# A change to a kernel

A Trainium2 kernel in Tile. Each change is traced through the code before it is run; then its result is given, and at the end why.

## The inputs

From the reference program:

~~~python
D_MODEL = 1024
BATCH = 1
SEQ = 1024
DEPTH = 1
N_MIXERS = 2
EPS = 1e-6
PLE_DIM = 256
SSD_EXPAND = 2
SSD_D_INNER = SSD_EXPAND * D_MODEL
SSD_HEAD_DIM = 64
SSD_N_HEADS = SSD_D_INNER // SSD_HEAD_DIM
SSD_N_GROUPS = 4
SSD_D_STATE = 128
SSD_CONV = 4
SSD_CHUNK = 128
SSD_CONV_DIM = SSD_D_INNER + 2 * SSD_N_GROUPS * SSD_D_STATE
SSD_IN_DIM = SSD_D_INNER + SSD_CONV_DIM + SSD_N_HEADS
SB_HEAD_DIM = 128
SB_N_HEADS = D_MODEL // SB_HEAD_DIM
SB_Q_BLOCK = 128
MOE_GROUPS = 8
MOE_EXPERTS_PER_GROUP = 8
MOE_EXPERTS = MOE_GROUPS * MOE_EXPERTS_PER_GROUP
MOE_TOP_K = 2
MOE_D_FF = 512
MOE_ROW_BLOCK = 128
N_SSD_LAYERS = (DEPTH + N_MIXERS - 1) // N_MIXERS
N_SB_LAYERS = DEPTH // N_MIXERS
kernel_name = "hybrid_ssd_stickbreaking_hmoe"
~~~

The reference program's inputs, by name, type and shape:

~~~text
x: float32 [1, 1024, 1024]
p: float32 [1, 1, 1024, 256]
ssd_norm: float32 [1, 1024]
ssd_w_in: float32 [1, 1024, 5152]
ssd_conv_w: float32 [1, 4, 3072]
ssd_conv_b: float32 [1, 3072]
ssd_dt_bias: float32 [1, 32]
ssd_a_log: float32 [1, 32]
ssd_d: float32 [1, 32]
ssd_gnorm: float32 [1, 2048]
ssd_w_out: float32 [1, 2048, 1024]
sb_norm: float32 [0, 1024]
sb_w_qkv: float32 [0, 1024, 3072]
sb_w_o: float32 [0, 1024, 1024]
moe_norm: float32 [1, 1024]
moe_w_rg: float32 [1, 1024, 8]
moe_b_rg: float32 [1, 8]
moe_w_re: float32 [1, 1024, 64]
moe_b_re: float32 [1, 64]
moe_w_gate: float32 [1, 64, 1024, 512]
moe_w_up: float32 [1, 64, 1024, 512]
moe_w_down: float32 [1, 64, 512, 1024]
ple_norm: float32 [1, 1024]
ple_w_gate: float32 [1, 1024, 1024]
ple_b_gate: float32 [1, 1024]
ple_w_proj: float32 [1, 256, 1024]
final_norm: float32 [1024]
~~~

## The kernel

This version passes the check below.

~~~python
import math
from contextlib import ExitStack
import concourse.bass as bass
import concourse.tile as tile
from concourse import mybir
F32 = mybir.dt.float32
F32R = mybir.dt.float32r
BF = mybir.dt.bfloat16
I32 = mybir.dt.int32
U32 = mybir.dt.uint32
AF = mybir.ActivationFunctionType
OP = mybir.AluOpType
PSUM = bass.MemoryType.PSUM
DRAM = bass.MemoryType.DRAM
T, D = 1024, 1024
DI, NH, HD, NG, NS, Q = 2048, 32, 64, 4, 128, 128
NCH = T // Q
KD = D // 128
HT, HC = T // 2, NCH // 2
EPS = 1e-6
NE, NGR, EPG, FF = 64, 8, 8, 512
CAP, GCAP = 64, 256
PD = 256
NOROW = 1.0e6
RING = 7
def bcast_rows(ap, n, off, width, extra=None):
    return bass.AP(tensor=ap.tensor, offset=ap.offset + off, ap=[[0, n]] + (extra or []) + [[1, width]])
def r_(ap):
    return ap.bitcast(F32)
class K:
    def __init__(self, tc, a, out):
        self.tc, self.nc, self.a, self.out = tc, tc.nc, a, out
        self.ctx = ExitStack()
    def pool(self, name, bufs=1, space=None, stack=None, **kw):
        if space is not None:
            kw["space"] = space
        return (stack or self.ctx).enter_context(self.tc.tile_pool(name=name, bufs=bufs, **kw))
    def rsqrt(self, out, ssq, n, tmp):
        nc = self.nc
        a, s, r = tmp
        nc.vector.tensor_scalar(a, ssq, 1.0 / n, EPS, op0=OP.mult, op1=OP.add)
        nc.scalar.activation(s, a, AF.Sqrt)
        nc.vector.reciprocal(r, s)
        nc.vector.tensor_mul(s, r, r)
        nc.vector.tensor_mul(s, s, a)
        nc.vector.tensor_scalar(s, s, -0.5, 1.5, op0=OP.mult, op1=OP.add)
        nc.vector.tensor_mul(out, r, s)
    def split(self, dst_h, dst_l, src):
        self.nc.scalar.activation(dst_h, src, AF.Copy)
        self.nc.vector.tensor_sub(dst_l, src, r_(dst_h))
    def consts(self):
        nc = self.nc
        c = self.c = self.pool("consts")
        jp = c.tile([128, 128], F32, name="jp")
        nc.gpsimd.iota(jp, pattern=[[1, 128]], base=0, channel_multiplier=-1,
                       allow_small_or_imprecise_dtypes=True)
        self.ident = c.tile([128, 128], F32, name="ident")
        nc.vector.tensor_scalar(self.ident, jp, 0.0, None, op0=OP.is_equal)
        self.tri = c.tile([128, 128], F32, name="tri")
        nc.vector.tensor_scalar(self.tri, jp, 0.0, None, op0=OP.is_ge)
        self.jp = jp
        self.ones = c.tile([128, 1], F32, name="ones")
        nc.vector.memset(self.ones, 1.0)
        self.iota = c.tile([128, 512], F32, name="iota")
        nc.gpsimd.iota(self.iota, pattern=[[1, 512]], base=0, channel_multiplier=0,
                       allow_small_or_imprecise_dtypes=True)
        self.tris = c.tile([128, 128], BF, name="tris")
        nc.vector.tensor_scalar(self.tris, jp, 0.0, None, op0=OP.is_gt)
        self.onesb = c.tile([128, 128], BF, name="onesb")
        nc.vector.memset(self.onesb, 1.0)
        self.flag = c.tile([1, 4], I32, name="flag")
        self.gd = c.tile([128, 8, NE], F32, name="gd")
    def ssd(self, st):
        nc, tc, a = self.nc, self.tc, self.a
        self.yn = self.pool("yn_d", space=DRAM).tile([DI, T], F32, name="yn")
        acd = self.pool("ac_d", space=DRAM).tile([NH, T], F32, name="acd")
        kw = dict(stack=st, reuse_waits="tile")
        vec = self.pool("vec", **kw)
        convw = vec.tile([128, 24, 4], F32, name="convw")
        convb = vec.tile([128, 24], F32, name="convb")
        gn = vec.tile([128, 16], F32, name="gn")
        dsk = vec.tile([128, 16], F32, name="dsk")
        db = vec.tile([128, NH], F32, name="db")
        al = vec.tile([128, NH], F32, name="al")
        wd = vec.tile([128, KD, NH], F32, name="wd")
        wdh = vec.tile([128, KD, NH], F32R, name="wdh")
        wdl = vec.tile([128, KD, NH], F32R, name="wdl")
        g_bc = vec.tile([128, D], F32, name="g_bc")
        carry = vec.tile([128, 24, 3], F32, name="carry")
        stc = [vec.tile([128, 8, HD], F32, name=f"stc{g}") for g in range(NG)]
        wk = self.pool("wk", 2, **kw)
        xbcp = self.pool("xbc", 14, **kw)
        zp = self.pool("zp", 8, **kw)
        rawp = self.pool("raw", 3, **kw)
        wraw = self.pool("wraw", 3, **kw)
        wsp = self.pool("wsp", 2, **kw)
        xTp = self.pool("xT", 1, **kw)
        w_in = a["w_in"].rearrange("(k p) c -> p k c", p=128)
        nc.sync.dma_start(g_bc, bcast_rows(a["ssd_norm"], 128, 0, D))
        def small_loads():
            nc.sync.dma_start(wd, w_in[:, :, 2 * DI + 1024:2 * DI + 1024 + NH])
            for t_, n in ((convw, "convw"), (convb, "convb"), (gn, "gnorm"), (dsk, "dskip")):
                nc.scalar.dma_start(t_, a[n])
            nc.scalar.dma_start(db, bcast_rows(a["dt_bias"], 128, 0, NH))
            nc.scalar.dma_start(al, bcast_rows(a["a_log"], 128, 0, NH))
            nc.scalar.activation(al, al, AF.Exp)
            self.split(wdh, wdl, wd)
        def x_half(hf):
            xh = xTp.tile([128, KD, HT], F32R, name="xh")
            xl = xTp.tile([128, KD, HT], F32R, name="xl")
            for i in range(HC):
                t = hf * HC + i
                xt = wk.tile([128, D], F32, name="ac")
                nc.sync.dma_start(xt, a["x"][t * 128:(t + 1) * 128, :])
                xs = wk.tile([128, D], F32, name="ec")
                ss = wk.tile([128, 1], F32, name="ss")
                nc.scalar.activation(xs, xt, AF.Square, accum_out=ss)
                rs = wk.tile([128, 1], F32, name="rs1")
                self.rsqrt(rs, ss, D, [wk.tile([128, 1], F32, name=f"tm{n}") for n in range(3)])
                nc.vector.scalar_tensor_tensor(xs, xt, rs, g_bc, op0=OP.mult, op1=OP.mult)
                ts = slice(i * 128, (i + 1) * 128)
                for k0 in range(0, KD, 4):
                    pt = self.ps_tp.tile([128, 4, 128], F32, name="tp")
                    for k in range(4):
                        nc.tensor.transpose(pt[:, k], xs[:, (k0 + k) * 128:(k0 + k + 1) * 128], self.ident)
                    self.split(xh[:, k0:k0 + 4, ts], xl[:, k0:k0 + 4, ts], pt)
            return xh, xl
        def mm3(ps, wh, wl, x):
            for k in range(KD):
                nc.tensor.matmul(ps, lhsT=wh[:, k], rhs=x[0][:, k], start=(k == 0), stop=False)
                nc.tensor.matmul(ps, lhsT=wh[:, k], rhs=x[1][:, k], start=False, stop=False)
                nc.tensor.matmul(ps, lhsT=wl[:, k], rhs=x[0][:, k], start=False, stop=(k == KD - 1))
        def step_sizes(hf, x):
            dT = wk.tile([NH, HT], F32, name="dT", bufs=1)
            ps = self.ps_mm.tile([128, 512], F32, name="mm")
            mm3(ps[:NH], wdh, wdl, x)
            nc.scalar.activation(dT, ps[:NH], AF.Copy)
            pt = self.ps_tp.tile([128, HC, NH], F32, name="tp")
            for c in range(HC):
                nc.tensor.transpose(pt[:, c], dT[:, c * Q:(c + 1) * Q], self.ident[:NH, :NH])
            sh = [128, HC, NH]
            v, e, s, q = (wk.tile(sh, F32, name=n, bufs=1) for n in ("dv", "de", "ds", "dq"))
            dt_s = wk.tile(sh, F32, name="dt_s")
            acs = wk.tile(sh, F32, name="acs")
            nc.vector.tensor_add(v, pt, db[:, None, :].to_broadcast(sh))
            nc.vector.tensor_scalar(e, v, -1.0, None, op0=OP.mult)
            nc.vector.tensor_tensor(e, e, v, op=OP.min)
            nc.scalar.activation(e, e, AF.Exp)
            nc.vector.tensor_scalar(s, e, 2.0, None, op0=OP.add)
            nc.vector.reciprocal(s, s)
            nc.vector.tensor_mul(s, s, e)
            nc.vector.tensor_mul(q, s, s)
            nc.vector.tensor_scalar(e, q, 2.0 / 17, 2.0 / 15, op0=OP.mult, op1=OP.add)
            for n in (13, 11, 9, 7, 5, 3, 1):
                nc.vector.tensor_mul(e, e, q)
                nc.vector.tensor_scalar(e, e, 2.0 / n, None, op0=OP.add)
            nc.vector.tensor_mul(e, e, s)
            nc.vector.scalar_tensor_tensor(dt_s, v, 0.0, e, op0=OP.max, op1=OP.add)
            nc.vector.scalar_tensor_tensor(q, dt_s, -1.0, al[:, None, :].to_broadcast(sh), op0=OP.mult, op1=OP.mult)
            pa = self.ps_tp.tile(sh, F32, name="tp")
            nc.tensor.matmul(pa, lhsT=self.tri, rhs=q, start=True, stop=True)
            nc.vector.tensor_copy(acs, pa)
            pt = self.ps_tp.tile([NH, HC, 128], F32, name="tp")
            for c in range(HC):
                nc.tensor.transpose(pt[:, c], acs[:, c], self.ident)
            aT = wk.tile([NH, HT], F32, name="aT", bufs=1)
            nc.scalar.activation(aT, pt, AF.Copy)
            nc.sync.dma_start(acd[:, hf * HT:(hf + 1) * HT], aT)
            return dt_s, acs
        def load(*c0):
            w = wraw.tile([128, KD, 256], F32, name="w")
            n = 256 // len(c0)
            for i, c in enumerate(c0):
                nc.sync.dma_start(w[:, :, i * n:(i + 1) * n], w_in[:, :, c:c + n])
            return w
        def proj(w, i, x):
            wh = wsp.tile([128, KD, 128], F32R, name="wh")
            wl = wsp.tile([128, KD, 128], F32R, name="wl")
            self.split(wh, wl, w[:, :, i * 128:(i + 1) * 128])
            ps = self.ps_mm.tile([128, 512], F32, name="mm")
            mm3(ps, wh, wl, x)
            return ps
        def conv_tile(hf, w, i, x, m):
            raw = rawp.tile([128, 3 + HT], F32, name="raw")
            if hf == 0:
                nc.gpsimd.memset(raw[:, 0:3], 0.0)
            else:
                nc.gpsimd.tensor_copy(raw[:, 0:3], carry[:, m])
            ps = proj(w, i, x)
            nc.scalar.activation(raw[:, 3:], ps, AF.Copy)
            if hf == 0:
                nc.gpsimd.tensor_copy(carry[:, m], raw[:, HT:HT + 3])
            o = xbcp.tile([128, HT], F32, name="xbc")
            nc.scalar.activation(o, raw[:, 3:], AF.Identity, scale=convw[:, m, 3:4], bias=convb[:, m:m + 1])
            for j in range(3):
                nc.vector.scalar_tensor_tensor(o, raw[:, j:j + HT], convw[:, m, j:j + 1], o,
                                               op0=OP.mult, op1=OP.add)
            nc.scalar.activation(o, o, AF.Silu)
            return o
        def z_tile(w, i, x):
            o = zp.tile([128, HT], F32, name="z")
            nc.scalar.activation(o, proj(w, i, x), AF.Silu)
            return o
        def project(hf, g, x):
            w = load(2 * DI + g * 128, 2 * DI + 512 + g * 128)
            bT = conv_tile(hf, w, 0, x, 16 + g)
            cT = conv_tile(hf, w, 1, x, 20 + g)
            xT, zT = [], []
            for j in range(2):
                w = load(DI + g * 512 + j * 256)
                xT += [conv_tile(hf, w, i, x, 4 * g + 2 * j + i) for i in range(2)]
            for j in range(2):
                w = load(g * 512 + j * 256)
                zT += [z_tile(w, i, x) for i in range(2)]
            return bT, cT, xT, zT
        def scan(hf, g, dt_s, acs, bT, cT, xT, zT):
            state = stc[g] if hf else None
            hs = slice(8 * g, 8 * g + 8)
            yzs = []
            ms = wk.tile([128, HC], F32, name="ms")
            for c in range(HC):
                cg = hf * HC + c
                cs = slice(c * Q, (c + 1) * Q)
                ac = wk.tile([128, 8, Q], F32, name="ac")
                nc.sync.dma_start(ac, bass.AP(tensor=acd.tensor, offset=acd[8 * g:8 * g + 1, cg * Q:cg * Q + 1].offset,
                                              ap=[[0, 128], [T, 8], [1, Q]]))
                px = self.ps_tp.tile([128, 8, HD], F32, name="tp")
                pxf = px.rearrange("p h d -> p (h d)")
                for j in range(4):
                    nc.tensor.transpose(pxf[:, j * 128:(j + 1) * 128], xT[j][:, cs], self.ident)
                pb = self.ps_tp.tile([128, 2, 128], F32, name="tp")
                nc.tensor.transpose(pb[:, 0], bT[:, cs], self.ident)
                nc.tensor.matmul(pb[:, 1], lhsT=bT[:, cs], rhs=cT[:, cs], start=True, stop=True)
                xc = wk.tile([128, 8, HD], F32, name="xc")
                nc.vector.tensor_mul(xc, px, dt_s[:, c, hs][:, :, None].to_broadcast([128, 8, HD]))
                bt = wk.tile([128, 128], F32, name="bt")
                nc.scalar.activation(bt, pb[:, 0], AF.Copy)
                cbm = wk.tile([128, 128], F32, name="cbm")
                nc.vector.tensor_mul(cbm, pb[:, 1], self.tri)
                ec = wk.tile([128, 8, Q], F32, name="ec")
                nc.scalar.activation(ec, ac, AF.Exp)
                for h in range(8):
                    nc.vector.tensor_scalar(ac[:, h], ac[:, h], acs[:, c, 8 * g + h:8 * g + h + 1], 0.0,
                                            op0=OP.subtract, op1=OP.min)
                nc.scalar.activation(ac, ac, AF.Exp)
                last = cg == NCH - 1
                if not last:
                    xd = wk.tile([128, 8, HD], F32, name="xd")
                    nc.vector.tensor_mul(xd, xc, ac[:, :, Q - 1:Q].to_broadcast([128, 8, HD]))
                    sn = stc[g] if c == HC - 1 else wk.tile([128, 8, HD], F32, name="st")
                    if cg:
                        nc.vector.tensor_mul(sn, state, ec[:, :, Q - 1:Q].to_broadcast([128, 8, HD]))
                nc.vector.tensor_mul(ac, ac, cbm[:, None, :].to_broadcast([128, 8, Q]))
                if cg:
                    nc.gpsimd.tensor_mul(ec, ec, cT[:, cs][:, None, :].to_broadcast([128, 8, Q]))
                py = self.ps_y.tile([128, 4, Q], F32, name="py")
                for h in range(8):
                    o = py[64 * (h % 2):64 * (h % 2) + 64, h // 2]
                    nc.tensor.matmul(o, lhsT=xc[:, h], rhs=ac[:, h], start=True, stop=(cg == 0))
                    if cg:
                        nc.tensor.matmul(o, lhsT=state[:, h], rhs=ec[:, h], start=False, stop=True)
                if not last:
                    pst = self.ps_y.tile([128, 8, HD], F32, name="pst")
                    nc.tensor.matmul(pst, lhsT=bt, rhs=xd, start=True, stop=True)
                    if cg:
                        nc.vector.tensor_add(sn, sn, pst)
                    else:
                        nc.vector.tensor_copy(sn, pst)
                    state = sn
                yz = wk.tile([128, 4, Q], F32, name="yz", bufs=5)
                for j in range(4):
                    nc.vector.scalar_tensor_tensor(yz[:, j], xT[j][:, cs], dsk[:, 4 * g + j:4 * g + j + 1],
                                                   py[:, j], op0=OP.mult, op1=OP.add)
                for j in range(4):
                    nc.vector.tensor_mul(yz[:, j], yz[:, j], zT[j][:, cs])
                yzs.append(yz)
                sq = wk.tile([128, 4, Q], F32, name="sq", bufs=1)
                nc.scalar.activation(sq, yz, AF.Square)
                nc.gpsimd.tensor_add(sq[:, 0:2], sq[:, 0:2], sq[:, 2:4])
                nc.gpsimd.tensor_add(sq[:, 0], sq[:, 0], sq[:, 1])
                pm = self.ps_tp.tile([128, 1], F32, name="tp")
                nc.tensor.matmul(pm, lhsT=sq[:, 0], rhs=self.ones, start=True, stop=True)
                nc.vector.tensor_copy(ms[:, c:c + 1], pm)
            rs = wk.tile([128, HC], F32, name="rs")
            self.rsqrt(rs, ms, 512, [wk.tile([128, HC], F32, name=f"nt{i}") for i in range(3)])
            pr = self.ps_tp.tile([128, HC, 128], F32, name="tp")
            for c in range(HC):
                nc.tensor.transpose(pr[:, c], rs[:, c:c + 1].to_broadcast([128, 128]), self.ident)
            for c in range(HC):
                cg = hf * HC + c
                for j in range(4):
                    nc.vector.scalar_tensor_tensor(yzs[c][:, j], yzs[c][:, j], gn[:, 4 * g + j:4 * g + j + 1],
                                                   pr[:, c], op0=OP.mult, op1=OP.mult)
                nc.sync.dma_start(
                    self.yn[g * 512:(g + 1) * 512, cg * Q:(cg + 1) * Q].rearrange("(j p) t -> p j t", p=128), yzs[c])
        xs_ = [x_half(0), None]
        small_loads()
        pend = None
        for hf in range(2):
            sizes = step_sizes(hf, xs_[hf])
            for g in range(NG):
                tiles = project(hf, g, xs_[hf])
                if hf == 0 and g == NG - 1:
                    xs_[1] = x_half(1)
                scan(hf, g, *sizes, *tiles)
    def out_router(self, st):
        nc, tc, a = self.nc, self.tc, self.a
        dp = self.pool("hd_p", space=DRAM)
        self.hd = dp.tile([T, D], F32, name="hd")
        self.meta = dp.tile([NGR * GCAP, 8], F32, name="meta")
        cp = self.pool("rc", 1, stack=st, reuse_waits="tile")
        fill = cp.tile([128, 16, 8], F32, name="fill")
        nc.gpsimd.memset(fill, 0.0)
        nc.gpsimd.memset(fill[:, :, 0:1], NOROW)
        nc.gpsimd.memset(fill[:, :, 1:3], -1.0)
        nc.gpsimd.dma_start(self.meta.rearrange("(p s) m -> p s m", p=128), fill)
        wr = cp.tile([128, KD, 72], F32, name="wr")
        nc.scalar.dma_start(wr[:, :, 0:8], a["w_rg"].rearrange("(k p) c -> p k c", p=128))
        nc.scalar.dma_start(wr[:, :, 8:72], a["w_re"].rearrange("(k p) c -> p k c", p=128))
        mg = cp.tile([128, KD], F32, name="mg")
        nc.scalar.dma_start(mg, a["moe_norm_kp"])
        for k in range(KD):
            nc.vector.tensor_scalar(wr[:, k], wr[:, k], mg[:, k:k + 1], None, op0=OP.mult)
        rb = cp.tile([128, 72], F32, name="rb")
        nc.scalar.dma_start(rb[:, 0:8], bcast_rows(a["b_rg"], 128, 0, 8))
        nc.scalar.dma_start(rb[:, 8:72], bcast_rows(a["b_re"], 128, 0, 64))
        macc = cp.tile([128, 72], BF, name="macc")
        nc.vector.memset(macc, 0.0)
        wp = self.pool("wo", 2, stack=st, reuse_waits="tile")
        rp = self.pool("rt", 2, stack=st, reuse_waits="tile")
        po_p, pr_p = self.ps_mm, self.ps_tp
        wo = a["w_out"].rearrange("(k p) c -> p k c", p=128)
        for t0, n in ((0, 2), (2, 2), (4, 2), (6, 2)):
            po = [[po_p.tile([128, 512], F32, name="mm") for _ in range(2)] for _ in range(n)]
            for k in range(16):
                if k % 2 == 0:
                    w = wp.tile([128, 2, D], F32, name="w")
                    nc.sync.dma_start(w, wo[:, k:k + 2])
                wh = wp.tile([128, D], F32R, name="wh")
                wl = wp.tile([128, D], F32R, name="wl")
                self.split(wh, wl, w[:, k % 2])
                y = wp.tile([128, 256], F32, name="y", bufs=3)
                nc.scalar.dma_start(y[:, :n * 128], self.yn[k * 128:(k + 1) * 128, t0 * 128:(t0 + n) * 128])
                yh = wp.tile([128, 256], F32R, name="yh")
                yl = wp.tile([128, 256], F32R, name="yl")
                self.split(yh[:, :n * 128], yl[:, :n * 128], y[:, :n * 128])
                for i in range(n):
                    for hf in range(2):
                        cs, ts = slice(hf * 512, hf * 512 + 512), slice(i * 128, i * 128 + 128)
                        nc.tensor.matmul(po[i][hf], lhsT=yh[:, ts], rhs=wh[:, cs], start=(k == 0), stop=False)
                        nc.tensor.matmul(po[i][hf], lhsT=yh[:, ts], rhs=wl[:, cs], start=False, stop=False)
                        nc.tensor.matmul(po[i][hf], lhsT=yl[:, ts], rhs=wh[:, cs], start=False, stop=(k == 15))
            for i in range(n):
                t = t0 + i
                h = rp.tile([128, D], F32, name="h")
                nc.sync.dma_start(h, a["x"][t * 128:(t + 1) * 128])
                for hf in range(2):
                    cs = slice(hf * 512, hf * 512 + 512)
                    nc.vector.tensor_add(h[:, cs], h[:, cs], po[i][hf])
                nc.sync.dma_start(self.hd[t * 128:(t + 1) * 128], h)
                self.route(t, h, rp, pr_p, wr, rb, macc)
        pc = pr_p.tile([1, 72], F32, name="tp")
        nc.tensor.matmul(pc, lhsT=self.onesb[:, 0:1], rhs=macc, start=True, stop=True)
        cm = rp.tile([1, 4], F32, name="cm")
        nc.vector.tensor_reduce(cm[:, 0:1], pc[:, 0:8], axis=mybir.AxisListType.X, op=OP.max)
        nc.vector.tensor_reduce(cm[:, 1:2], pc[:, 8:72], axis=mybir.AxisListType.X, op=OP.max)
        nc.vector.tensor_scalar(cm[:, 2:3], cm[:, 0:1], float(GCAP), None, op0=OP.is_gt)
        nc.vector.scalar_tensor_tensor(cm[:, 3:4], cm[:, 1:2], float(CAP), cm[:, 2:3], op0=OP.is_gt, op1=OP.max)
        nc.vector.tensor_copy(self.flag[:, 0:1], cm[:, 3:4])
    def route(self, t, h, rp, pr_p, wr, rb, macc):
        nc = self.nc
        X = mybir.AxisListType.X
        def tl(name, w, dt=F32):
            return rp.tile([128, w], dt, name=name)
        me = tl("me", 8)
        u = tl("u", D)
        ss = tl("ss", 1)
        nc.scalar.activation(u, h, AF.Square, accum_out=ss)
        self.rsqrt(me[:, 5:6], ss, D, [tl(f"rt{i}", 1) for i in range(3)])
        nc.vector.tensor_scalar(u, h, me[:, 5:6], None, op0=OP.mult)
        uT = rp.tile([128, KD, 128], F32, name="uT", bufs=1)
        for k0 in (0, 4):
            pt = pr_p.tile([128, 4, 128], F32, name="tp")
            for k in range(4):
                nc.tensor.transpose(pt[:, k], u[:, (k0 + k) * 128:(k0 + k + 1) * 128], self.ident)
            nc.scalar.activation(uT[:, k0:k0 + 4], pt, AF.Copy)
        pl = pr_p.tile([128, 72], F32, name="tp")
        for k in range(KD):
            nc.tensor.matmul(pl, lhsT=uT[:, k], rhs=wr[:, k], start=(k == 0), stop=(k == KD - 1))
        L = tl("L", 72)
        nc.vector.tensor_add(L, pl, rb)
        mx = tl("mx", 8)
        ix = tl("ix", 8, U32)
        nc.vector.max(mx, L[:, 0:8])
        nc.vector.max_index(ix, mx, L[:, 0:8])
        gi = tl("gi", 1)
        nc.vector.tensor_copy(gi, ix[:, 0:1])
        nm = tl("nm", 1)
        nc.vector.tensor_scalar(nm, mx[:, 0:1], -1.0, None, op0=OP.mult)
        eg = tl("eg", 8)
        sg = tl("sg", 1)
        nc.scalar.activation(eg, L[:, 0:8], AF.Exp, bias=nm, accum_out=sg)
        gw = tl("gw", 1)
        nc.vector.reciprocal(gw, sg)
        M = tl("M", 72, BF)
        og = tl("og", 8)
        nc.vector.tensor_scalar(og, self.iota[:, 0:8], gi, None, op0=OP.is_equal)
        em = rp.tile([128, NGR, EPG], F32, name="em")
        nc.vector.tensor_mul(em, L[:, 8:72].rearrange("p (g e) -> p g e", g=NGR),
                             og[:, :, None].to_broadcast([128, NGR, EPG]))
        es = tl("es", 8)
        nc.vector.tensor_reduce(es, em.rearrange("p g e -> p e g"), axis=X, op=OP.add)
        mx2 = tl("mx2", 8)
        ix2 = tl("ix2", 8, U32)
        nc.vector.max(mx2, es)
        nc.vector.max_index(ix2, mx2, es)
        ei = tl("ei", 2)
        nc.vector.tensor_copy(ei, ix2[:, 0:2])
        d = tl("d", 4)
        nc.vector.tensor_sub(d[:, 0:1], mx2[:, 1:2], mx2[:, 0:1])
        nc.scalar.activation(d[:, 1:2], d[:, 0:1], AF.Exp)
        nc.vector.tensor_scalar(d[:, 2:3], d[:, 1:2], 1.0, None, op0=OP.add)
        nc.vector.reciprocal(d[:, 3:4], d[:, 2:3])
        nc.vector.tensor_mul(me[:, 3:4], d[:, 3:4], gw)
        nc.vector.tensor_mul(me[:, 4:5], me[:, 3:4], d[:, 1:2])
        id_ = tl("id", 2)
        g8 = tl("g8", 1)
        nc.vector.tensor_scalar(g8, gi, float(EPG), None, op0=OP.mult)
        nc.vector.tensor_scalar(id_, ei, g8, None, op0=OP.add)
        oh = rp.tile([128, 2, NE], F32, name="oh")
        for k in range(2):
            nc.vector.tensor_scalar(oh[:, k], self.iota[:, 0:NE], id_[:, k:k + 1], None, op0=OP.is_equal)
        nc.vector.tensor_copy(M[:, 0:8], og)
        nc.vector.tensor_add(M[:, 8:72], oh[:, 0], oh[:, 1])
        gt = tl("gt", NE)
        nc.vector.tensor_scalar(gt, oh[:, 1], me[:, 4:5], None, op0=OP.mult)
        nc.vector.scalar_tensor_tensor(self.gd[:, t], oh[:, 0], me[:, 3:4], gt, op0=OP.mult, op1=OP.add)
        pp = pr_p.tile([128, 72], F32, name="tp")
        nc.tensor.matmul(pp, lhsT=self.tris, rhs=M, start=True, stop=(t == 0))
        if t:
            nc.tensor.matmul(pp, lhsT=self.onesb, rhs=macc, start=False, stop=True)
        nc.vector.tensor_add(macc, macc, M)
        pos = tl("pos", 4)
        scr = tl("scr", NE)
        nc.vector.scalar_tensor_tensor(scr[:, 0:8], og, 1.0, pp[:, 0:8], op0=OP.mult, op1=OP.mult,
                                       accum_out=pos[:, 0:1])
        for k in range(2):
            nc.vector.scalar_tensor_tensor(scr, oh[:, k], 1.0, pp[:, 8:72], op0=OP.mult, op1=OP.mult,
                                           accum_out=pos[:, 1 + k:2 + k])
        nc.vector.scalar_tensor_tensor(me[:, 1:3], ei, float(CAP), pos[:, 1:3], op0=OP.mult, op1=OP.add)
        nc.vector.memset(me[:, 6:8], 0.0)
        nc.gpsimd.iota(me[:, 0:1], pattern=[[0, 1]], base=t * 128, channel_multiplier=1,
                       allow_small_or_imprecise_dtypes=True)
        de = tl("de", 3)
        nc.vector.tensor_scalar(de[:, 0:1], pos[:, 0:1], float(GCAP), NOROW, op0=OP.is_ge, op1=OP.mult)
        nc.vector.scalar_tensor_tensor(de[:, 1:2], gi, float(GCAP), pos[:, 0:1], op0=OP.mult, op1=OP.add)
        di = tl("di", 1, I32)
        nc.vector.tensor_add(di, de[:, 0:1], de[:, 1:2])
        nc.gpsimd.indirect_dma_start(out=self.meta, out_offset=bass.IndirectOffsetOnAxis(ap=di[:, 0:1], axis=0),
                                     in_=me, in_offset=None, bounds_check=NGR * GCAP - 1, oob_is_err=False)
    def moe_weights(self, st):
        nc, a = self.nc, self.a
        cp = self.pool("mc", 1, stack=st, reuse_waits="tile")
        wpg = cp.tile([128, KD, D], F32, name="wpg")
        nc.scalar.dma_start(wpg, a["ple_w_gate"].rearrange("(k p) c -> p k c", p=128))
        wpp = cp.tile([128, 2, D], F32, name="wpp")
        nc.scalar.dma_start(wpp, a["ple_w_proj"].rearrange("(k p) c -> p k c", p=128))
        pn = cp.tile([128, KD], F32, name="pn")
        nc.scalar.dma_start(pn, a["ple_norm_kp"])
        bg = cp.tile([128, D], F32, name="bg")
        nc.scalar.dma_start(bg, bcast_rows(a["ple_b_gate"], 128, 0, D))
        fn = cp.tile([128, D], F32, name="fn")
        nc.scalar.dma_start(fn, bcast_rows(a["final_norm"], 128, 0, D))
        mgp = cp.tile([128, KD], F32, name="mgp")
        nc.scalar.dma_start(mgp, a["moe_norm_pk"])
        for k in range(KD):
            nc.gpsimd.tensor_scalar(wpg[:, k], wpg[:, k], pn[:, k:k + 1], 1.0, op0=OP.mult, op1=OP.mult)
        self.pl = (wpg, wpp, bg, fn, mgp)
    def moe_buffers(self, st):
        nc = self.nc
        hp = self.pool("hgp", 1, stack=st, reuse_waits="tile")
        self.hgs, self.pgs = [], []
        for i in range(3):
            hg = hp.tile([128, 2, D], F32, name=f"hg{i}")
            nc.gpsimd.memset(hg, 0.0)
            self.hgs.append(hg)
            pg = hp.tile([128, 2, PD], F32, name=f"pg{i}")
            nc.gpsimd.memset(pg, 0.0)
            self.pgs.append(pg)
        self.ring = self.pool("ring", RING, stack=st, reuse_waits="tile")
    def moe(self, s2, sa):
        nc, tc, a = self.nc, self.tc, self.a
        wpg, wpp, bg, fn, mgp = self.pl
        hgs, pgs, ring = self.hgs, self.pgs, self.ring
        kw = dict(stack=sa, reuse_waits="tile")
        gp = self.pool("gp", 1, **kw)
        wk = self.pool("wk2", 1, **kw)
        ps1 = self.pool("psb", 1, PSUM, sa, reuse_waits="tile")
        ps2 = self.pool("psc", 2, PSUM, sa, reuse_waits="tile")
        wg = a["w_gate"].rearrange("e (p k) f -> e p k f", k=KD)
        wu = a["w_up"].rearrange("e (p k) f -> e p k f", k=KD)
        wd = a["w_down"].rearrange("e (p k) c -> e p k c", k=4)
        def half(src, e, k0, n):
            w = ring.tile([128, 2048], F32, name="w")
            w3 = w.rearrange("p (k f) -> p k f", k=n)
            nc.sync.dma_start(w3, src[e, :, k0:k0 + n])
            return w3
        G = {}
        def fetch(g):
            m = gp.tile([128, 2, 8], F32, name="m", bufs=3)
            nc.scalar.dma_start(m, self.meta[g * GCAP:(g + 1) * GCAP].rearrange("(i p) c -> p i c", p=128))
            ix = gp.tile([128, 2], I32, name="ix", bufs=3)
            nc.vector.tensor_copy(ix, m[:, :, 0])
            hg, pg = hgs[g % 3], pgs[g % 3]
            for i in range(2):
                off = bass.IndirectOffsetOnAxis(ap=ix[:, i:i + 1], axis=0)
                nc.gpsimd.indirect_dma_start(out=hg[:, i], out_offset=None, in_=self.hd, in_offset=off,
                                             bounds_check=T - 1, oob_is_err=False)
                nc.gpsimd.indirect_dma_start(out=pg[:, i], out_offset=None, in_=a["p"], in_offset=off,
                                             bounds_check=T - 1, oob_is_err=False)
            G[g] = (m, ix, hg, pg)
        def prep(g):
            m, ix, hg, pg = G[g]
            S = gp.tile([128, 2, 512], F32R, name="S")
            ST = gp.tile([128, 2, 4, 128], F32R, name="ST", bufs=2)
            gw = gp.tile([128, 4], F32, name="gw", bufs=2)
            XT = gp.tile([128, KD, 512], F32, name="XT")
            pw = ps1.tile([128, 4], F32, name="pt")
            Sw = []
            for i in range(2):
                s0 = wk.tile([128, 512], F32, name="s0")
                s1 = wk.tile([128, 512], F32, name="s1")
                sw = wk.tile([128, 512], F32, name="sw", bufs=2)
                nc.vector.tensor_scalar(s0, self.iota, m[:, i, 1:2], None, op0=OP.is_equal)
                nc.vector.tensor_scalar(s1, self.iota, m[:, i, 2:3], None, op0=OP.is_equal)
                nc.vector.tensor_add(S[:, i], s0, s1)
                nc.vector.tensor_scalar(s1, s1, m[:, i, 4:5], None, op0=OP.mult)
                nc.vector.scalar_tensor_tensor(sw, s0, m[:, i, 3:4], s1, op0=OP.mult, op1=OP.add)
                Sw.append(sw)
                pt = ps2.tile([128, 4, 128], F32, name="pc")
                for j in range(4):
                    nc.tensor.transpose(pt[:, j], r_(S[:, i, j * 128:(j + 1) * 128]), self.ident)
                nc.scalar.activation(ST[:, i], pt, AF.Copy)
            for j in range(4):
                for i in range(2):
                    nc.tensor.matmul(pw[:, j:j + 1], lhsT=Sw[i][:, j * 128:(j + 1) * 128], rhs=self.ones,
                                     start=(i == 0), stop=(i == 1))
            nc.vector.tensor_copy(gw, pw)
            for k0 in range(0, KD, 2):
                uh, ul = [], []
                for i in range(2):
                    src = hg[:, i].rearrange("q (p k) -> q k p", k=KD)[:, k0:k0 + 2]
                    h_ = wk.tile([128, 2, 128], F32R, name="uh", bufs=4)
                    l_ = wk.tile([128, 2, 128], F32R, name="ul", bufs=4)
                    nc.scalar.activation(h_, src, AF.Copy, scale=m[:, i, 5:6])
                    nc.vector.scalar_tensor_tensor(l_, src, m[:, i, 5:6], r_(h_), op0=OP.mult, op1=OP.subtract)
                    uh.append(h_)
                    ul.append(l_)
                for k in range(2):
                    px = ps2.tile([128, 512], F32, name="pc")
                    for i in range(2):
                        nc.tensor.matmul(px, lhsT=uh[i][:, k], rhs=S[:, i], start=(i == 0), stop=False)
                        nc.tensor.matmul(px, lhsT=ul[i][:, k], rhs=S[:, i], start=False, stop=(i == 1))
                    nc.scalar.activation(XT[:, k0 + k], px, AF.Copy, scale=mgp[:, k0 + k:k0 + k + 1])
            G[g] += (ST, gw, XT)
        def mm2(ps, xt, w, n, k0, K, cs=slice(None)):
            for k in range(n):
                for b in range(2):
                    nc.tensor.matmul(ps[64 * b:64 * b + 64], lhsT=xt(k0 + k, b), rhs=w[b][:, k, cs],
                                     start=(k0 + k == 0), stop=(k0 + k == K - 1))
        P = {}
        def xt_of(g, j):
            XT = G[g][6]
            return lambda k, b: XT[:, k, (2 * j + b) * 64:(2 * j + b) * 64 + 64]
        def up(g, j, which):
            src, name = ((wg, "pgate"), (wu, "pup"))[which]
            e = g * EPG + 2 * j
            ps = ps1.tile([128, 512], F32, name=name)
            for k0 in (0, 4):
                w = [half(src, e + b, k0, 4) for b in range(2)]
                mm2(ps, xt_of(g, j), w, 4, k0, KD)
            if which == 0:
                sg = wk.tile([128, 512], F32, name="sg")
                nc.scalar.activation(sg, ps, AF.Silu)
                P[g, j] = sg
                return
            sg = P[g, j]
            gw = G[g][5]
            hh = wk.tile([128, 4, 128], F32, name="hh")
            nc.vector.scalar_tensor_tensor(hh.rearrange("q k p -> q p k"), sg.rearrange("q (p k) -> q p k", k=4),
                                           gw[:, j:j + 1], ps.rearrange("q (p k) -> q p k", k=4),
                                           op0=OP.mult, op1=OP.mult)
            pt = ps1.tile([128, 4, 128], F32, name="pt")
            for k in range(4):
                nc.tensor.transpose(pt[:, k], hh[:, k], self.ident)
            hT = wk.tile([128, 4, 128], F32, name="hT")
            nc.scalar.activation(hT, pt, AF.Copy)
            P[g, j] = hT
        def down(g, j):
            hg, ST, hT = G[g][2], G[g][4], P.pop((g, j))
            e = g * EPG + 2 * j
            py = [ps1.tile([128, 512], F32, name=f"py{hf}") for hf in range(2)]
            for k0 in (0, 2):
                w = [half(wd, e + b, k0, 2) for b in range(2)]
                for hf in range(2):
                    mm2(py[hf], lambda k, b: hT[:, k, 64 * b:64 * b + 64], w, 2, k0, 4,
                        slice(hf * 512, hf * 512 + 512))
            for hf in range(2):
                cs = slice(hf * 512, hf * 512 + 512)
                yh = wk.tile([128, 512], F32R, name="yh")
                yl = wk.tile([128, 512], F32R, name="yl")
                self.split(yh, yl, py[hf])
                for i in range(2):
                    pc = ps2.tile([128, 512], F32, name="pc")
                    nc.tensor.matmul(pc, lhsT=ST[:, i, j], rhs=yh, start=True, stop=False)
                    nc.tensor.matmul(pc, lhsT=ST[:, i, j], rhs=yl, start=False, stop=True)
                    nc.vector.tensor_add(hg[:, i, cs], hg[:, i, cs], pc)
        def ple(h, p, store, wk=wk, ps2=ps2):
            v = wk.tile([128, D], F32, name="v")
            ss = wk.tile([128, 2], F32, name="ss")
            tmp = [wk.tile([128, 1], F32, name=f"n{i}") for i in range(3)]
            nc.scalar.activation(v, h, AF.Square, accum_out=ss[:, 0:1])
            self.rsqrt(ss[:, 0:1], ss[:, 0:1], D, tmp)
            nc.vector.tensor_scalar(v, h, ss[:, 0:1], None, op0=OP.mult)
            vT = wk.tile([128, KD, 128], F32, name="vT")
            for k0 in (0, 4):
                pt = ps2.tile([128, 4, 128], F32, name="pc")
                for k in range(4):
                    nc.tensor.transpose(pt[:, k], v[:, (k0 + k) * 128:(k0 + k + 1) * 128], self.ident)
                nc.scalar.activation(vT[:, k0:k0 + 4], pt, AF.Copy)
            pt = ps2.tile([128, 2, 128], F32, name="pc")
            for k in range(2):
                nc.tensor.transpose(pt[:, k], p[:, k * 128:(k + 1) * 128], self.ident)
            pT = wk.tile([128, 2, 128], F32, name="pT")
            nc.scalar.activation(pT, pt, AF.Copy)
            for hf in range(2):
                cs = slice(hf * 512, hf * 512 + 512)
                pq = ps2.tile([128, 512], F32, name="pc")
                for k in range(KD):
                    nc.tensor.matmul(pq, lhsT=vT[:, k], rhs=wpg[:, k, cs], start=(k == 0), stop=(k == KD - 1))
                gt = wk.tile([128, 512], F32, name="gt")
                nc.vector.tensor_add(gt, pq, bg[:, cs])
                nc.scalar.activation(gt, gt, AF.Sigmoid)
                pq = ps2.tile([128, 512], F32, name="pc")
                for k in range(2):
                    nc.tensor.matmul(pq, lhsT=pT[:, k], rhs=wpp[:, k, cs], start=(k == 0), stop=(k == 1))
                nc.vector.tensor_mul(gt, gt, pq)
                nc.vector.tensor_add(h[:, cs], h[:, cs], gt)
            nc.scalar.activation(v, h, AF.Square, accum_out=ss[:, 1:2])
            self.rsqrt(ss[:, 1:2], ss[:, 1:2], D, tmp)
            nc.vector.scalar_tensor_tensor(v, h, ss[:, 1:2], fn, op0=OP.mult, op1=OP.mult)
            store(v)
        def ple_g(g, i):
            m, ix, hg, pg = G[g][:4]
            ple(hg[:, i], pg[:, i], lambda v: nc.gpsimd.indirect_dma_start(
                out=self.out, out_offset=bass.IndirectOffsetOnAxis(ap=ix[:, i:i + 1], axis=0), in_=v, in_offset=None,
                bounds_check=T - 1, oob_is_err=False))
        late = []
        fetch(0)
        fetch(1)
        seq = [(g, j) for g in range(NGR) for j in range(4)]
        for n, (g, j) in enumerate(seq):
            if j == 0:
                prep(g)
            up(g, j, 0)
            if n:
                down(*seq[n - 1])
            up(g, j, 1)
            if j == 0 and g:
                for i in range(2):
                    late.append((g - 1, i))
            if j == 3:
                for x in late:
                    ple_g(*x)
                late = []
                if g + 2 < NGR:
                    fetch(g + 2)
        down(*seq[-1])
        for x in late + [(NGR - 1, 0), (NGR - 1, 1)]:
            ple_g(*x)
        sa.close()
        s2.close()
        self.general(ple, mgp)
    def all(self):
        self.consts()
        tail, sa = ExitStack(), ExitStack()
        ps = ExitStack()
        self.ps_mm = self.pool("ps_mm", 4, PSUM, ps)
        self.ps_tp = self.pool("ps_tp", 2, PSUM, ps)
        self.ps_y = self.pool("ps_y", 1, PSUM, ps)
        self.ssd(sa)
        sa.close()
        self.moe_weights(tail)
        s2 = ExitStack()
        self.moe_buffers(s2)
        sa = ExitStack()
        self.out_router(sa)
        sa.close()
        ps.close()
        self.moe(s2, sa)
        tail.close()
    def general(self, ple, mgp):
        nc, tc, a = self.nc, self.tc, self.a
        over = nc.values_load(self.flag[:, 0:1], min_val=0, max_val=1)
        with tc.If(over != 0):
            st = ExitStack()
            bp = self.pool("fb", 1, stack=st)
            ps = self.pool("fps", 1, PSUM, st)
            ps2 = self.pool("fps2", 2, PSUM, st)
            hs = bp.tile([128, 8, D], F32, name="hs")
            uT = bp.tile([128, KD, T], F32, name="fuT")
            nc.sync.dma_start(hs, self.hd.rearrange("(t p) c -> p t c", p=128))
            for t in range(8):
                v = bp.tile([128, D], F32, name="v")
                ss = bp.tile([128, 1], F32, name="fss")
                tmp = [bp.tile([128, 1], F32, name=f"n{i}") for i in range(3)]
                nc.scalar.activation(v, hs[:, t], AF.Square, accum_out=ss)
                self.rsqrt(ss, ss, D, tmp)
                nc.vector.tensor_scalar(v, hs[:, t], ss, None, op0=OP.mult)
                vk = v.rearrange("q (p k) -> q k p", k=KD)
                for k in range(KD):
                    pt = ps2.tile([128, 128], F32, name="pc")
                    nc.tensor.transpose(pt, vk[:, k], self.ident)
                    nc.scalar.activation(uT[:, k, t * 128:(t + 1) * 128], pt, AF.Copy, scale=mgp[:, k:k + 1])
            with tc.For_i(0, NE, 1) as e:
                ge = bp.tile([128, 8], F32, name="ge")
                nc.vector.tensor_copy(ge, self.gd[:, :, bass.ds(e, 1)].rearrange("p t o -> p (t o)"))
                ws = []
                for n, r in (("w_gate", KD), ("w_up", KD), ("w_down", 4)):
                    w = bp.tile([128, 4096], F32, name="f" + n)
                    nc.sync.dma_start(w, a[n].rearrange("e (p k) f -> e p (k f)", k=r)[bass.ds(e, 1)]
                                      .rearrange("o p f -> (o p) f"))
                    ws.append(w.rearrange("p (k f) -> p k f", k=r))
                for t in range(8):
                    pg = ps.tile([128, 512], F32, name="fpg")
                    pu = ps.tile([128, 512], F32, name="fpu")
                    for pp, w in ((pg, ws[0]), (pu, ws[1])):
                        for k in range(KD):
                            nc.tensor.matmul(pp, lhsT=uT[:, k, t * 128:(t + 1) * 128], rhs=w[:, k],
                                             start=(k == 0), stop=(k == KD - 1))
                    sg = bp.tile([128, 512], F32, name="fsg")
                    nc.scalar.activation(sg, pg, AF.Silu)
                    hh = bp.tile([128, 512], F32, name="fhh")
                    nc.vector.scalar_tensor_tensor(hh, sg, ge[:, t:t + 1], pu, op0=OP.mult, op1=OP.mult)
                    pt = ps2.tile([128, 4, 128], F32, name="pc")
                    for k in range(4):
                        nc.tensor.transpose(pt[:, k], hh.rearrange("q (p k) -> q k p", k=4)[:, k], self.ident)
                    hT = bp.tile([128, 4, 128], F32, name="fhT")
                    nc.scalar.activation(hT, pt, AF.Copy)
                    for hf in range(2):
                        cs = slice(hf * 512, hf * 512 + 512)
                        py = ps2.tile([128, 512], F32, name="pc")
                        for k in range(4):
                            nc.tensor.matmul(py, lhsT=hT[:, k], rhs=ws[2][:, k, cs], start=(k == 0), stop=(k == 3))
                        nc.vector.tensor_add(hs[:, t, cs], hs[:, t, cs], py)
            for t in range(8):
                p = bp.tile([128, PD], F32, name="fp")
                nc.sync.dma_start(p, a["p"][t * 128:(t + 1) * 128])
                ple(hs[:, t], p, lambda v: nc.sync.dma_start(self.out[t * 128:(t + 1) * 128], v), bp, ps2)
            st.close()
def _inputs(i):
    import numpy as np
    c = np.ascontiguousarray
    kp = lambda v, n: c(v.reshape(n, 128).T)
    return {
        "x": c(i["x"][0]), "p": c(i["p"][0, 0]), "w_in": c(i["ssd_w_in"][0]), "ssd_norm": c(i["ssd_norm"][0]),
        "convw": c(i["ssd_conv_w"][0].reshape(4, 24, 128).transpose(2, 1, 0)),
        "convb": kp(i["ssd_conv_b"][0], 24), "gnorm": kp(i["ssd_gnorm"][0], 16),
        "dskip": kp(np.repeat(i["ssd_d"][0], HD), 16),
        "dt_bias": c(i["ssd_dt_bias"][0]), "a_log": c(i["ssd_a_log"][0]), "w_out": c(i["ssd_w_out"][0]),
        "moe_norm_kp": kp(i["moe_norm"][0], 8), "moe_norm_pk": c(i["moe_norm"][0].reshape(128, 8)),
        "w_rg": c(i["moe_w_rg"][0]), "w_re": c(i["moe_w_re"][0]),
        "b_rg": c(i["moe_b_rg"][0]), "b_re": c(i["moe_b_re"][0]),
        "w_gate": c(i["moe_w_gate"][0]), "w_up": c(i["moe_w_up"][0]), "w_down": c(i["moe_w_down"][0]),
        "ple_norm_kp": kp(i["ple_norm"][0], 8), "ple_w_gate": c(i["ple_w_gate"][0]),
        "ple_b_gate": c(i["ple_b_gate"][0]), "ple_w_proj": c(i["ple_w_proj"][0]), "final_norm": c(i["final_norm"]),
    }
def kernel(**inputs):
    import numpy as np
    import concourse.bacc as _bacc
    from concourse.bass_utils import run_bass_kernel_spmd as _run
    arrays = {f"in_{n}_dram": v for n, v in _inputs({n: np.asarray(v) for n, v in inputs.items()}).items()}
    nc = _bacc.Bacc("TRN2", target_bir_lowering=False, num_devices=1)
    aps = {n[3:-5]: nc.dram_tensor(n, v.shape, mybir.dt.from_np(v.dtype), kind="ExternalInput").ap()
           for n, v in arrays.items()}
    out = nc.dram_tensor("out_0_dram", (T, D), F32, kind="ExternalOutput").ap()
    with tile.TileContext(nc) as tc:
        k = K(tc, aps, out)
        with k.ctx:
            k.all()
    r = _run(nc, [arrays], core_ids=[0])
    return np.asarray(r.results[0]["out_0_dram"]).reshape(1, T, D)
~~~

## The check

Each version is built for the chip and then run in the instruction-level simulator with its race detector on. The run must end, and the outputs must be finite and agree with the reference within bounds. A version can fail by a data race, a semaphore race, a deadlock, NaN or inf, wrong values, a read of memory that it has not written, or a refusal by the build. The simulator fills memory that was never written with NaN and refuses most reads of bytes that still belong to an earlier tile. Tile gives a tile its slot at its first write; tiles of one tag take their slots in the order in which the code first writes them, while other ready work may be reordered; a deadlock over slots is found when the kernel is built. The race detector takes semaphore waits and drains, with what follows from them, as order. Queue order serves between TensorE's matmuls and transposes, except in the row-tile case below; on another engine it does not order a compute instruction's write after an earlier compute instruction's read, whatever the distance. It also counts as data races, when nothing orders them, two engines on one PSUM bank and 32-partition quadrant, reads included; two matmuls from different row tiles of one tiling mode into one bank and quadrant; and two Pool instructions in which different Q7 cores both read or both write the same 16 partitions, the cores being counted from each operand's start partition. A wait on an engine's compute instruction covers its earlier compute instructions. Most reads of SBUF or PSUM bytes last written under another tensor's name are refused, padding included.

## Change 1, to the kernel above

~~~diff
--- before.py
+++ after.py
@@ -525,6 +525,7 @@
             ST = gp.tile([128, 2, 4, 128], F32R, name="ST", bufs=2)
             gw = gp.tile([128, 4], F32, name="gw", bufs=2)
             XT = gp.tile([128, KD, 512], F32, name="XT")
+            G[g] += (ST, gw, XT)
             pw = ps1.tile([128, 4], F32, name="pt")
             Sw = []
             for i in range(2):
@@ -546,6 +547,7 @@
                     nc.tensor.matmul(pw[:, j:j + 1], lhsT=Sw[i][:, j * 128:(j + 1) * 128], rhs=self.ones,
                                      start=(i == 0), stop=(i == 1))
             nc.vector.tensor_copy(gw, pw)
+            yield
             for k0 in range(0, KD, 2):
                 uh, ul = [], []
                 for i in range(2):
@@ -562,7 +564,7 @@
                         nc.tensor.matmul(px, lhsT=uh[i][:, k], rhs=S[:, i], start=(i == 0), stop=False)
                         nc.tensor.matmul(px, lhsT=ul[i][:, k], rhs=S[:, i], start=False, stop=(i == 1))
                     nc.scalar.activation(XT[:, k0 + k], px, AF.Copy, scale=mgp[:, k0 + k:k0 + k + 1])
-            G[g] += (ST, gw, XT)
+                yield
         def mm2(ps, xt, w, n, k0, K, cs=slice(None)):
             for k in range(n):
                 for b in range(2):
@@ -579,10 +581,13 @@
             for k0 in (0, 4):
                 w = [half(src, e + b, k0, 4) for b in range(2)]
                 mm2(ps, xt_of(g, j), w, 4, k0, KD)
+                if k0 == 0:
+                    yield
             if which == 0:
                 sg = wk.tile([128, 512], F32, name="sg")
                 nc.scalar.activation(sg, ps, AF.Silu)
                 P[g, j] = sg
+                yield
                 return
             sg = P[g, j]
             gw = G[g][5]
@@ -596,6 +601,7 @@
             hT = wk.tile([128, 4, 128], F32, name="hT")
             nc.scalar.activation(hT, pt, AF.Copy)
             P[g, j] = hT
+            yield
         def down(g, j):
             hg, ST, hT = G[g][2], G[g][4], P.pop((g, j))
             e = g * EPG + 2 * j
@@ -605,6 +611,8 @@
                 for hf in range(2):
                     mm2(py[hf], lambda k, b: hT[:, k, 64 * b:64 * b + 64], w, 2, k0, 4,
                         slice(hf * 512, hf * 512 + 512))
+                if k0 == 0:
+                    yield
             for hf in range(2):
                 cs = slice(hf * 512, hf * 512 + 512)
                 yh = wk.tile([128, 512], F32R, name="yh")
@@ -615,7 +623,9 @@
                     nc.tensor.matmul(pc, lhsT=ST[:, i, j], rhs=yh, start=True, stop=False)
                     nc.tensor.matmul(pc, lhsT=ST[:, i, j], rhs=yl, start=False, stop=True)
                     nc.vector.tensor_add(hg[:, i, cs], hg[:, i, cs], pc)
-        def ple(h, p, store, wk=wk, ps2=ps2):
+            yield
+        def ple(h, p, store, wk=wk, ps2=ps2, psq=None):
+            psq = psq or ps1
             v = wk.tile([128, D], F32, name="v")
             ss = wk.tile([128, 2], F32, name="ss")
             tmp = [wk.tile([128, 1], F32, name=f"n{i}") for i in range(3)]
@@ -628,56 +638,71 @@
                 for k in range(4):
                     nc.tensor.transpose(pt[:, k], v[:, (k0 + k) * 128:(k0 + k + 1) * 128], self.ident)
                 nc.scalar.activation(vT[:, k0:k0 + 4], pt, AF.Copy)
+            yield
             pt = ps2.tile([128, 2, 128], F32, name="pc")
             for k in range(2):
                 nc.tensor.transpose(pt[:, k], p[:, k * 128:(k + 1) * 128], self.ident)
             pT = wk.tile([128, 2, 128], F32, name="pT")
             nc.scalar.activation(pT, pt, AF.Copy)
+            yield
             for hf in range(2):
                 cs = slice(hf * 512, hf * 512 + 512)
-                pq = ps2.tile([128, 512], F32, name="pc")
+                pq = psq.tile([128, 512], F32, name="pq")
                 for k in range(KD):
                     nc.tensor.matmul(pq, lhsT=vT[:, k], rhs=wpg[:, k, cs], start=(k == 0), stop=(k == KD - 1))
+                    if k % 2:
+                        yield
                 gt = wk.tile([128, 512], F32, name="gt")
                 nc.vector.tensor_add(gt, pq, bg[:, cs])
                 nc.scalar.activation(gt, gt, AF.Sigmoid)
-                pq = ps2.tile([128, 512], F32, name="pc")
+                pq = psq.tile([128, 512], F32, name="pq")
                 for k in range(2):
                     nc.tensor.matmul(pq, lhsT=pT[:, k], rhs=wpp[:, k, cs], start=(k == 0), stop=(k == 1))
                 nc.vector.tensor_mul(gt, gt, pq)
                 nc.vector.tensor_add(h[:, cs], h[:, cs], gt)
+                if hf == 0:
+                    yield
             nc.scalar.activation(v, h, AF.Square, accum_out=ss[:, 1:2])
             self.rsqrt(ss[:, 1:2], ss[:, 1:2], D, tmp)
             nc.vector.scalar_tensor_tensor(v, h, ss[:, 1:2], fn, op0=OP.mult, op1=OP.mult)
             store(v)
+            yield
         def ple_g(g, i):
             m, ix, hg, pg = G[g][:4]
-            ple(hg[:, i], pg[:, i], lambda v: nc.gpsimd.indirect_dma_start(
+            return ple(hg[:, i], pg[:, i], lambda v: nc.gpsimd.indirect_dma_start(
                 out=self.out, out_offset=bass.IndirectOffsetOnAxis(ap=ix[:, i:i + 1], axis=0), in_=v, in_offset=None,
                 bounds_check=T - 1, oob_is_err=False))
-        late = []
+        def chain(*gens):
+            for x in gens:
+                yield from x
+        def steps(g):
+            yield from up(g, 0, 0)
+            yield from up(g, 0, 1)
+            for j in range(1, 4):
+                yield from up(g, j, 0)
+                yield from down(g, j - 1)
+                yield from up(g, j, 1)
         fetch(0)
         fetch(1)
-        seq = [(g, j) for g in range(NGR) for j in range(4)]
-        for n, (g, j) in enumerate(seq):
-            if j == 0:
-                prep(g)
-            up(g, j, 0)
-            if n:
-                down(*seq[n - 1])
-            up(g, j, 1)
-            if j == 0 and g:
-                for i in range(2):
-                    late.append((g - 1, i))
-            if j == 3:
-                for x in late:
-                    ple_g(*x)
-                late = []
-                if g + 2 < NGR:
+        for _ in prep(0):
+            pass
+        for g in range(NGR):
+            fill = chain(ple_g(g - 1, 0), ple_g(g - 1, 1)) if g else iter(())
+            for n, _ in enumerate(steps(g)):
+                next(fill, None)
+                if n == 18 and g + 2 < NGR:
                     fetch(g + 2)
-        down(*seq[-1])
-        for x in late + [(NGR - 1, 0), (NGR - 1, 1)]:
-            ple_g(*x)
+            for _ in fill:
+                pass
+            nxt = prep(g + 1) if g + 1 < NGR else iter(())
+            next(nxt, None)
+            next(nxt, None)
+            for _ in down(g, 3):
+                next(nxt, None)
+            for _ in nxt:
+                pass
+        for _ in chain(ple_g(NGR - 1, 0), ple_g(NGR - 1, 1)):
+            pass
         sa.close()
         s2.close()
         self.general(ple, mgp)
@@ -756,7 +781,8 @@
             for t in range(8):
                 p = bp.tile([128, PD], F32, name="fp")
                 nc.sync.dma_start(p, a["p"][t * 128:(t + 1) * 128])
-                ple(hs[:, t], p, lambda v: nc.sync.dma_start(self.out[t * 128:(t + 1) * 128], v), bp, ps2)
+                for _ in ple(hs[:, t], p, lambda v: nc.sync.dma_start(self.out[t * 128:(t + 1) * 128], v), bp, ps2, ps2):
+                    pass
             st.close()
 def _inputs(i):
     import numpy as np
~~~

### Trace

1. The hunks, in diff order.
   - `prep`: `G[g] += (ST, gw, XT)` moves before the contents are written. Yields come after the `gw` copy and after each `k0` pass. Tags: gp S/ST/gw/XT, psb "pt", psc "pc".
   - `up`: a yield after the first half of the weights and one at the end. Banks "pgate", "pup", "pt".
   - `down`: a yield after `k0 == 0` and one at the end. Banks "py0", "py1", "pc".
   - `ple`: becomes a generator with a new argument `psq`. The gate and projection accumulators move from tag "pc" to a new tag "pq".
   - `ple_g`: returns the generator.
   - Driver: `chain`, `steps`, `fill`, a fetch at `n == 18`, and `prep(g + 1)` run around `down(g, 3)`.
   - `general`: iterates `ple(..., bp, ps2, ps2)`.

2. PSUM space. `ps1` has one buffer for each of pt, pgate, pup, py0, py1 and now pq, so 6 banks. `ps2` has "pc" with 2 buffers. The sum is 8 banks, exactly the 8 that the Trainium skill's PSUM page gives. In `general`, fps holds fpg and fpu (2) and fps2 holds "pc" ×2 and "pq" ×2 (4), so 6. `sa.close()` ends the earlier pools first. Space closes.

3. Open accumulation groups across yields. "pgate" stays open across a yield in `up` while `ple` runs matmuls into "pq" or transposes into "pc". "py0" and "py1" stay open while the filler or `prep` uses "pc". Each is a different bank, and a `start=True` clears only its own bank and quadrants. Every "pc" tile is filled and read between two yields, so none is held over one. No group is cleared by another. Closed.

4. Does the early `G[g] +=` expose unwritten tiles? `prep(0)` is drained by `for _ in prep(0)`. `prep(g + 1)` is drained by `for _ in nxt` before `steps(g + 1)`. Indices stay [4]=ST, [5]=gw, [6]=XT, and `ple_g` takes `[:4]`. Closed by `for _ in nxt: pass`.

5. Single-buffer tiles in `prep(g + 1)` ahead of `down(g, 3)`. XT has one slot. XT(g)'s last reader is the `up(g, 3, 1)` matmuls inside `steps(g)`, already issued. S(g) is read only in `prep(g)`. ST and gw have 2 slots, and `down(g, 3)` reads ST(g) while ST(g+1) fills the other. ST(g-1)'s last reader is `down(g-1, 3)`, which is earlier. "pt": `up(g, 3, 1)` reads its tile into hT before `pw` is first written. hT has one slot, and `down(g, j-1)` in `steps` comes before `up(g, j, 1)` writes the next one. sg: `up(g, j, 0)` to `up(g, j, 1)`, with no other sg between. All close.

6. Does `ple_g(g - 1, ...)` start after `down(g - 1, 3)`? That `down` is drained at the tail of group g-1, before the `fill` of group g is pulled. Closed.

7. Wk tags of `ple` (v, ss, n0..2, vT, pT, gt) are not used by `up`, `down` or `prep`. The two `ple_g` generators are chained, not interleaved. The first pq is read by the `tensor_add` into gt before the second is written. Closed.

8. Counting the fetch. Yields of one `ple`: after vT 1, after pT 2, hf=0 with k=1,3,5,7 giving 3 to 6, `if hf == 0` 7, hf=1 giving 8 to 11, after `store(v)` 12. Two of them make 24.
   `steps(g)`: `up(.,0,0)` 2, `up(.,0,1)` 2, then three times (2+2+2)=18. The total is 22, so n runs 0..21.
   At each n, `next(fill, None)` runs first. At n=18 it has run 19 times: 12 finish `ple_g(g-1, 0)`, and 7 bring `ple_g(g-1, 1)` to its `hf == 0` yield. Still unissued: the hf=1 half, `tensor_add(h[:, cs], h[:, cs], gt)`, the second Square, and `store(v)`.

9. Which buffers does `fetch(g + 2)` take then? `hgs[(g+2) % 3]` is `hgs[(g-1) % 3]`, the very `hg` whose `[:, 1]` the unfinished `ple` still reads. In the version before, `ple_g(*x)` for g-1 ran before `fetch(g + 2)`. Trips:
   - g=0: `fill` is empty, and `fetch(2)` takes hgs[2] and the third slot of "m" and "ix". Harmless.
   - g=1: `fetch(3)` takes hgs[0], while `ple_g(0, 1)` is at yield 7.
   - g=5: `fetch(7)` takes hgs[1], while `ple_g(4, 1)` is mid-way.
   - g=6, 7: no fetch.
   So from g=1 the gather of group 3 is written into `hg0[:, 1]` in program order before the rest of `ple_g(0, 1)` reads it. Taken alone this would give wrong values with proper semaphores.

10. Can g=1 be scheduled at all? "ix" has `bufs=3`: ix(0), ix(1), ix(2) hold the slots. `fetch(3)`'s `tensor_copy(ix, m[:, :, 0])` is ix(3)'s first write and needs a slot. The oldest, ix(0), is released only after all its accessors, and the last is the indirect store in `ple_g(0, 1)` with `ap=ix[:, i:i + 1]`. ix(1) and ix(2) are no help, since their stores send `v` tiles, which need the one slot of tag "v" that the unfinished `ple_g(0, 1)` holds.

11. Can that store run before ix(3) is written? It sends `v`, written by `scalar_tensor_tensor(v, h, ss[:, 1:2], fn, ...)`, which reads `h = hg0[:, 1]`. In program order the last whole write of `hg0[:, 1]` ahead of that is the `fetch(3)` gather, so the `tensor_add` on h (hf=1), the Square and v all depend on the gather. The gather takes its offsets from ix(3). The chain is: ix(3) write → slot of ix(0) → store of `ple_g(0, 1)` → v → `hg0[:, 1]` → gather of group 3 → ix(3) write. It is a closed cycle. Reordering of ready work cannot break it, because each link is a data dependency or a slot release.

12. Does the same hold for "m"? m(0) is read only by `prep(0)` and the ix(0) copy, so it is released and m(3) gets its slot. Only ix carries the cycle.

13. Remaining place: `general`. `psq or ps1` receives a pool object, and the lambda over `t` is consumed within its own iteration. Nothing fails there.

14. Weighing. The overwritten `hg` would yield wrong values, but the kernel never gets that far: the slot cycle over ix at g=1 exists on every schedule and is met when slots are assigned. The forecast is a deadlock found by the build.

Verdict before the run: it deadlocks (chance of passing: 3 in 100).

### Result

The version deadlocked.

~~~text
DeadlockException: Deadlock detected!
Tile ix_9560 (needed by I-9561, InstTensorCopy from kernel.py::513) is waiting for a slot of tag 'ix' (without tag= or offset=, a tile's tag is its name) of pool 'gp' (bufs=3); all of that tag's slots are held by ix_8373, ix_8389, ix_8851.
Tile m_11772 (needed by I-11773, InstDMACopy from kernel.py::511) is waiting for a slot of tag 'm' (without tag= or offset=, a tile's tag is its name) of pool 'gp' (bufs=3); all of that tag's slots are held by m_10296, m_11034, m_9558.
Tile v_9858 (needed by I-9863, InstActivation from kernel.py::632) is waiting for a slot of tag 'v' (without tag= or offset=, a tile's tag is its name) of pool 'wk2' (bufs=1); all of that tag's slots are held by v_9398.
Tile ss_9859 (needed by I-9863, InstActivation from kernel.py::632) is waiting for a slot of tag 'ss' (without tag= or offset=, a tile's tag is its name) of pool 'wk2' (bufs=1); all of that tag's slots are held by ss_9399.
Tile s0_11168 (needed by I-11171, InstTensorScalarPtr from kernel.py::535) is waiting for a slot of tag 's0' (without tag= or offset=, a tile's tag is its name) of pool 'wk2' (bufs=1); all of that tag's slots are held by s0_11154.
Tile s1_11169 (needed by I-11172, InstTensorScalarPtr from kernel.py::536) is waiting for a slot of tag 's1' (without tag= or offset=, a tile's tag is its name) of pool 'wk2' (bufs=1); all of that tag's slots are held by s1_11155.
Tile S_11149 (needed by I-11159, InstTensorTensor from kernel.py::537) is waiting for a slot of tag 'S' (without tag= or offset=, a tile's tag is its name) of pool 'gp' (bufs=1); all of that tag's slots are held by S_10411.
Tile yh_10020 (needed by I-10022, InstActivation from kernel.py::49) is waiting for a slot of tag 'yh' (without tag= or offset=, a tile's tag is its name) of pool 'wk2' (bufs=1); all of that tag's slots are held by yh_10008.
[cut]
~~~

## Trying a fix

Steps 10 and 11 found this fault: `ix_9560`, needed by I-9561, is ix(3) of `fetch(3)`, and holders `ix_8373`, `ix_8389`, `ix_8851` are ix(0) to ix(2). `v_9858` waiting on `v_9398` fits the stuck `ple_g(0, 1)`. `fetch(g + 2)` must follow the drained `fill`.

~~~diff
--- before.py
+++ after.py
@@ -691,8 +691,8 @@
             for n, _ in enumerate(steps(g)):
                 next(fill, None)
-                if n == 18 and g + 2 < NGR:
-                    fetch(g + 2)
             for _ in fill:
                 pass
+            if g + 2 < NGR:
+                fetch(g + 2)
             nxt = prep(g + 1) if g + 1 < NGR else iter(())
             next(nxt, None)
~~~

With `fill` drained first, both stores of group g-1 precede `fetch(g + 2)`, so ix(g-1) can be released and `hgs[(g - 1) % 3]` has had its last read. `prep(g + 1)` still finds its group fetched one trip earlier. No tile is added, and PSUM stays at 8 banks. The remaining risk is a second slot cycle between `prep(g + 1)` and `down(g, 3)`, which the first deadlock could have hidden; their tags show none. Chance of passing: 90 in 100.

The patched version passed the check.

The run confirms that moving the fetch behind the drained `fill` removes the deadlock, and that no second slot cycle was hidden; the patched version was not run on a chip. The patch cures the fault. It gives up only the early fetch inside `steps(g)`, while the generators and the "pq" bank stay. No other printed place needs the same mending. The run tested the hunks together, so none is proven alone.

## Why change 1 failed

The deciding rule is Tile's: a tile's slot is freed only when all its accessors are done, and a new tile of the tag takes a slot at its first write. A prefetch must therefore not stand, in code order, ahead of a use that keeps the slot occupied when that use depends on the prefetch. Before the change, `ple_g(*x)` for group g-1 stood in full ahead of `fetch(g + 2)`.

On a chip. The build stops while the instructions are being ordered, so no program exists and nothing reaches a chip.

The trace in hindsight. The forecast was right. Steps 8 to 11 decided it, and they hold: the yield count, then the shared `hg` buffer, then the cycle over "ix". The result bears out step 10, with three "ix" holders and a fourth tile waiting. It also fits step 12: m_9558 is a holder of tag "m", so that tile got its slot, likely in the same fetch as ix_9560. The wait of m_11772 is likely for a later group. The wrong values that step 9 foresaw were masked by the deadlock and never ran. The patched version avoids them too, since the gather now comes after the last reads of `hg` in code order.

To carry over. When a prefetch is moved into a loop that interleaves generators, count the yields to see how far the last user of the recycled buffers has come, check that every read of the buffer's old contents stands ahead of the prefetch in code order, and check that no slot the prefetch needs is held by a tile with a use that depends on the prefetch.
